# A change to a kernel

A Trainium2 kernel in raw Bass. Each change is traced through the code before it is run; then its result is given, and at the end why.

## The inputs

From the reference program:

~~~python
D_MODEL = 2048
BATCH = 1
SEQ = 256
DEPTH = 1
MIX_WIDTH = D_MODEL
SSM_WIDTH = MIX_WIDTH // 2
ATTN_WIDTH = MIX_WIDTH - SSM_WIDTH
SSM_GROUP = 16
SSM_GROUPS = SSM_WIDTH // SSM_GROUP
SSM_STATE = 64
HEAD_DIM = 64
N_HEADS = ATTN_WIDTH // HEAD_DIM
Q_BLOCK = 128
D_FF = ((8 * D_MODEL // 3 + 255) // 256) * 256
N_MOD = 6
EPS = 1e-6
DT_MIN = 1e-3
DT_MAX = 1e-1
IN_COLS = SSM_WIDTH + 3 * ATTN_WIDTH
kernel_name = "hybrid_s5_stickbreaking_adaln_block"
_drawn_inputs = setup_inputs
def setup_inputs(seed: int = 0) -> dict:
    key = jax.random.key(seed)
    ks = jax.random.split(key, 24)
    f32 = jnp.float32
    nrm = lambda k, shape, s: (jax.random.normal(k, shape, f32) * s)
    x = jax.random.normal(ks[0], (BATCH, SEQ, D_MODEL), f32)
    c = jax.random.normal(ks[1], (BATCH, D_MODEL), f32)
    w_ada = nrm(ks[2], (DEPTH, D_MODEL, N_MOD * D_MODEL), D_MODEL ** -0.5)
    b_ada = nrm(ks[3], (DEPTH, N_MOD * D_MODEL), 0.01)
    g_mix = 1.0 + nrm(ks[4], (DEPTH, D_MODEL), 0.02)
    w_in = nrm(ks[5], (DEPTH, D_MODEL, IN_COLS), D_MODEL ** -0.5)
    a_re = -0.5 + nrm(ks[6], (DEPTH, SSM_GROUPS, SSM_STATE), 0.01)
    a_im = (math.pi * jnp.arange(SSM_STATE, dtype=f32))[None, None, :] + nrm(ks[7], (DEPTH, SSM_GROUPS, SSM_STATE), 0.01)
    log_dt = jax.random.uniform(ks[8], (DEPTH, SSM_GROUPS), f32, math.log(DT_MIN), math.log(DT_MAX))
    b_re = nrm(ks[9], (DEPTH, SSM_GROUPS, SSM_STATE, SSM_GROUP), (2 * SSM_GROUP) ** -0.5)
    b_im = nrm(ks[10], (DEPTH, SSM_GROUPS, SSM_STATE, SSM_GROUP), (2 * SSM_GROUP) ** -0.5)
    c_re = nrm(ks[11], (DEPTH, SSM_GROUPS, SSM_GROUP, SSM_STATE), SSM_STATE ** -0.5)
    c_im = nrm(ks[12], (DEPTH, SSM_GROUPS, SSM_GROUP, SSM_STATE), SSM_STATE ** -0.5)
    d_skip = nrm(ks[13], (DEPTH, SSM_GROUPS, SSM_GROUP), 1.0)
    w_glu = nrm(ks[14], (DEPTH, SSM_WIDTH, SSM_WIDTH), SSM_WIDTH ** -0.5)
    q_gain = 1.0 + nrm(ks[15], (DEPTH, HEAD_DIM), 0.02)
    k_gain = 1.0 + nrm(ks[16], (DEPTH, HEAD_DIM), 0.02)
    g_ssm_out = 1.0 + nrm(ks[17], (DEPTH, SSM_WIDTH), 0.02)
    g_attn_out = 1.0 + nrm(ks[18], (DEPTH, ATTN_WIDTH), 0.02)
    w_out = nrm(ks[19], (DEPTH, MIX_WIDTH, D_MODEL), MIX_WIDTH ** -0.5)
    g_ffn = 1.0 + nrm(ks[20], (DEPTH, D_MODEL), 0.02)
    w_gate = nrm(ks[21], (DEPTH, D_MODEL, D_FF), D_MODEL ** -0.5)
    w_up = nrm(ks[22], (DEPTH, D_MODEL, D_FF), D_MODEL ** -0.5)
    w_down = nrm(ks[23], (DEPTH, D_FF, D_MODEL), D_FF ** -0.5)
    return {"x": x, "c": c, "w_ada": w_ada, "b_ada": b_ada, "g_mix": g_mix, "w_in": w_in,
            "a_re": a_re, "a_im": a_im, "log_dt": log_dt, "b_re": b_re, "b_im": b_im,
            "c_re": c_re, "c_im": c_im, "d_skip": d_skip, "w_glu": w_glu,
            "q_gain": q_gain, "k_gain": k_gain, "g_ssm_out": g_ssm_out, "g_attn_out": g_attn_out,
            "w_out": w_out, "g_ffn": g_ffn, "w_gate": w_gate, "w_up": w_up, "w_down": w_down}
def setup_inputs(seed=0):
    import zlib
    import numpy as np
    out = dict(_drawn_inputs(seed))
    spreads = {}
    factors = {'b_ada': 3.413,
     'g_mix': 5.591,
     'a_re': 8.0,
     'q_gain': 8.0,
     'k_gain': 8.0,
     'g_ssm_out': 7.675,
     'g_attn_out': 7.515,
     'g_ffn': 4.33}
    for name, (base, spread) in spreads.items():
        noise = np.random.default_rng([zlib.crc32(name.encode()), seed]).standard_normal(out[name].shape)
        drawn = base * np.exp(spread * noise) if base else spread * noise
        out[name] = __import__('jax').numpy.asarray(drawn.astype(out[name].dtype))
    for name, factor in factors.items():
        out[name] = (out[name] * factor).astype(out[name].dtype)
    return out
~~~

## The kernel

This version passes the check below. Parts that the changes do not touch are left out, as marked.

~~~python
import math
from contextlib import ExitStack
import numpy as np
import concourse.bass as bass
from concourse import mybir
P = 128
D = 2048
T = 256
KD = D // P
SW = 1024
KS = SW // P
GROUPS, GH, NS = 64, 16, 64
ST = GROUPS * NS // P
DH = 64
FF = 5632
KF = FF // P
NMOD = 6 * D
EPS = 1e-6
TC = 128
NC = T // TC
CK, CW = 2, 512
RAW, SPL, ADA = 8, 4, 4
FB = CW // P
IN_B, IN_C = 4 * SW // CW, KD // CK
GLU_B, GLU_C = SW // CW, KS // CK
OUT_B, OUT_C = D // CW, KD // CK
UP_B, UP_C = 2 * FF // CW, KD // CK
DN_B, DN_C = D // CW, KF // CK
# ... lines 29 to 32 left out
ALL_C = DN_C0 + DN_B * DN_C
# ... lines 34 to 37 left out
ADA_G = NMOD // CW
ADA_C = KD // CK
ADA_IN0 = 2 * D // CW
ADA_MID0 = ADA_IN0 + IN_B
ADA_UP0 = ADA_MID0 + 4
def build(nc, a):
    f32, f32r, bf16, i32 = mybir.dt.float32, mybir.dt.float32r, mybir.dt.bfloat16, mybir.dt.int32
    ALU, ACT, AX = mybir.AluOpType, mybir.ActivationFunctionType, mybir.AxisListType
    ds = bass.ds
    def chunks(w):
        return w.rearrange("(c t p) n -> c p t n", t=CK, p=P)
# ... lines 49 to 52 left out
    with ctx:
        def sb(name, shape, dt=f32):
            return ctx.enter_context(nc.sbuf_tensor(name, shape, dt))
        def sem(name):
            return ctx.enter_context(nc.semaphore(name))
        raw = sb("raw", [P, RAW, CK, CW])
        hi = sb("hi", [P, SPL, CK, CW], f32r)
        lo = sb("lo", [P, SPL, CK, CW], f32r)
        resid = sb("resid", [P, KD, T])
        xs_at = (nc.sbuf_base + 31) // 32 * 32
        xs = sb("xs", [P, KD, 2 * T], f32r)
        ar_at = (nc.sbuf_base + 31) // 32 * 32
# ... lines 65 to 72 left out
        vec1 = sb("vec1", [P, P])
        vec2 = sb("vec2", [P, 106])
        mods = sb("mods", [P, NMOD // P])
        a_mix = sb("a_mix", [P, KD])
        a_ffn = sb("a_ffn", [P, KD])
        cs = sb("cs", [P, KD])
# ... lines 79 to 82 left out
        def over(name, base, at, shape, dt=f32):
            return nc.alloc_sbuf_tensor_at(name, shape, dt, offset=base + 4 * at)
        tabs = over("tabs", ar_at, 0, [P, 2, ST, TC])
        uqkv = over("uqkv", ar_at, 8192, [P, 32, T])
        b_bar = over("b_bar", ar_at, 16384, [P, 2, ST, GH])
        ada_acc = over("ada_acc", ar_at, 17408, [P, 2, CW])
        ada_raw = over("ada_raw", ar_at, 18432, [P, ADA, CK, CW])
        x_tok = over("x_tok", ar_at, 8192, [P, 2, D])
        x_n = over("x_n", ar_at, 8192, [P, KD, T])
        b_raw = over("b_raw", ar_at, 12288, [P, 2, ST, GH])
        rows = over("rows", ar_at, 13312, [P, 2, P])
        ldt = over("ldt", ar_at, 13568, [P, GROUPS])
        tiny = over("tiny", ar_at, 13632, [P, 24, ST])
        tiny_i = over("tiny_i", ar_at, 14400, [P, ST], i32)
        nrm = over("nrm", ar_at, 14432, [P, T])
        sqx = over("sqx", ar_at, 14720, [P, 2, 2, T])
        ptmp = over("ptmp", xs_at, 0, [P, 2, ST, TC // 2])
        ptiny = over("ptiny", xs_at, 4096, [P, 3, ST])
        btmp = over("btmp", xs_at, 4224, [P, 2, ST, GH])
        c_raw = over("c_raw", xs_at, 0, [P, KS, 2, NS])
        bx = over("bx", xs_at, 1024, [P, 2, 4, 2, GH])
        cx = over("cx", xs_at, 1280, [P, 2, 2, NS])
# ... lines 105 to 125 left out
        acc = ctx.enter_context(nc.psum_tensor("acc", [P, 8, 512], f32))
        def ps(bank, lo_=0, n=512):
            return acc[:, bank, lo_:lo_ + n]
        rows_in, x_in, b_in, c_in, out_done = sem("rows_in"), sem("x_in"), sem("b_in"), sem("c_in"), sem("out_done")
        raw_full = [sem(f"raw_full{s}") for s in range(RAW)]
        ada_full = [sem(f"ada_full{s}") for s in range(ADA)]
        hi_ready, lo_ready = sem("hi_ready"), sem("lo_ready")
        chunk_done = sem("chunk_done")
        acc_ready = sem("acc_ready")
        acc_free = sem("acc_free")
        ada_mac, ada_sum, mod_ready = sem("ada_mac"), sem("ada_sum"), sem("mod_ready")
        cols_ready = sem("cols_ready")
        dve_const = sem("dve_const")
        rows_t, vec_ready, cs_ready, lam_ready = sem("rows_t"), sem("vec_ready"), sem("cs_ready"), sem("lam_ready")
        dve_chain, pool_chain, act_chain = sem("dve_chain"), sem("pool_chain"), sem("act_chain")
        tab_ready, bbar_ready = sem("tab_ready"), sem("bbar_ready")
        xt_ps, xt_ready, sqx_ready, ssx_ready = sem("xt_ps"), sem("xt_ready"), sem("sqx_ready"), sem("ssx_ready")
        sqx_used, rx_ready = sem("sqx_used"), sem("rx_ready")
        xf_ready, xhi_ready, xlo_ready = sem("xf_ready"), sem("xhi_ready"), sem("xlo_ready")
# ... lines 145 to 164 left out
        def store(eng, b):
            for i in range(2):
                eng.wait_ge(ot_ready, 2 * b + i + 3)
                eng.dma_start(a["out"][i * P:(i + 1) * P, b * CW:(b + 1) * CW], out_s[:, b % 2, i, :]).then_inc(out_done, 16)
        @block.sync
        def _(sp_):
            def weights(first_chunk, k, slot, src, cols):
                sp_.dma_start(raw[:, slot, :, cols[0]:cols[1]], src).then_inc(raw_full[slot], 16)
            def ada_chunk(chunk, c, s, group, wait=True):
                if wait:
                    sp_.wait_ge(ada_mac, CK * (chunk - ADA) + CK)
                sp_.dma_start(ada_raw[:, s, :, :], w_ada[c, :, :, ds(group * CW, CW)]).then_inc(ada_full[s], 16)
            def row(i, at, n, src):
                sp_.dma_start(rows[at:at + n, i, :], src).then_inc(rows_in, 16)
            row(0, 0, 96, a["b_ada"].rearrange("(r c) -> r c", c=P))
            row(0, 96, 16, a["c"].rearrange("(r c) -> r c", c=P))
# ... lines 181 to 190 left out
                              ).then_inc(rows_in, 16)
            sp_.dma_start(ldt[:, :], a["log_dt"].rearrange("(o n) -> o n", o=1).to_broadcast([P, GROUPS])
                          ).then_inc(rows_in, 16)
            for c in range(ADA_C):
                ada_chunk(c, c, c % ADA, 0, wait=c >= ADA)
            for i in range(2):
                sp_.dma_start(x_tok[:, i, :], a["x"][i * P:(i + 1) * P, :]).then_inc(x_in, 16)
            for i, name in enumerate(("b_re", "b_im")):
                sp_.dma_start(b_raw[:, i, :, :], a[name].rearrange("(t g) n h -> (g n) t h", g=2)).then_inc(b_in, 16)
            with sp_.Fori(1, ADA_IN0) as g:
                for c in range(ADA_C):
                    ada_chunk(g * ADA_C + c, c, c % ADA, g)
            for c in range(IN_C):
                sp_.dma_start(raw[:, c, :, :], w_in[c, :, :, 0:CW]).then_inc(raw_full[c], 16)
                ada_chunk(ADA_IN0 * ADA_C + c, c, c % ADA, ADA_IN0)
            with sp_.Fori(1, IN_B) as b:
                for c in range(IN_C):
                    sp_.wait_ge(lo_ready, b * IN_C + c - RAW + 1)
                    sp_.dma_start(raw[:, c, :, :], w_in[c, :, :, ds(b * CW, CW)]).then_inc(raw_full[c], 16)
                    ada_chunk((b + ADA_IN0) * ADA_C + c, c, c % ADA, b + ADA_IN0)
            for c in range(GLU_B * GLU_C):
                sp_.wait_ge(lo_ready, GLU_C0 + c - RAW + 1)
                sp_.dma_start(raw[:, c % RAW, :, :],
                              w_glu[c % GLU_C, :, :, (c // GLU_C) * CW:(c // GLU_C + 1) * CW]).then_inc(raw_full[c % RAW], 16)
            sp_.wait_ge(chunk_done, SPL + GLU_C0)
            for i, name in enumerate(("c_re", "c_im")):
                sp_.dma_start(c_raw[:, :, i, :], a[name].rearrange("(f g) h n -> (g h) f n", f=KS)).then_inc(c_in, 16)
            with sp_.Fori(0, 4) as g:
                for c in range(ADA_C):
                    ada_chunk((g + ADA_MID0) * ADA_C + c, c, c % ADA, g + ADA_MID0)
            for n in range(OUT_B * OUT_C):
                b, c = divmod(n, OUT_C)
                sp_.wait_ge(lo_ready, OUT_C0 + n - RAW + 1)
                sp_.dma_start(raw[:, c, :, :], w_out[(c + KS // CK) % OUT_C, :, :, b * CW:(b + 1) * CW]).then_inc(raw_full[c], 16)
            def up_block(b):
                for c in range(UP_C):
                    sp_.wait_ge(lo_ready, b * UP_C + (UP_C0 + c - RAW + 1))
                    for w, cols in ((w_gate, (0, 256)), (w_up, (256, 512))):
                        sp_.dma_start(raw[:, c, :, cols[0]:cols[1]], w[c, :, :, ds(b * 256, 256)]).then_inc(raw_full[c], 16)
            with sp_.Fori(0, 4) as g:
                for half in range(2):
                    up_block(g * 2 + half)
                    for c in range(ADA_C // 2 * half, ADA_C // 2 * (half + 1)):
                        ada_chunk((g + ADA_UP0) * ADA_C + c, c, c % ADA, g + ADA_UP0)
            with sp_.Fori(8, UP_B) as b:
                up_block(b)
            for b in range(DN_B):
# ... lines 238 to 246 left out
        def _(pool):
            n = [0]
            def link(ins):
                n[0] += 1
                ins.then_inc(pool_chain, 1)
                pool.wait_ge(pool_chain, n[0])
# ... lines 253 to 274 left out
                link(g.memset(eps[:, i:i + 1], v))
            g.memset(eps[:, 4:5], 1.5).then_inc(cols_ready, 1)
            pool.wait_ge(lam_ready, 1)
            cosp, sinp = tabs[:, 0, :, :], tabs[:, 1, :, :]
            def unit(j):
                c_, s_ = cosp[:, :, j], sinp[:, :, j]
                t0, t1 = ptiny[:, 0, :], ptiny[:, 1, :]
                link(g.tensor_tensor(t0, c_, c_, ALU.mult))
                link(g.tensor_tensor(t1, s_, s_, ALU.mult))
                link(g.tensor_tensor(t0, t0, t1, ALU.add))
                link(g.tensor_scalar(t0, t0, -0.5, 1.5, ALU.mult, ALU.add))
                link(g.tensor_tensor(c_, c_, t0, ALU.mult))
                link(g.tensor_tensor(s_, s_, t0, ALU.mult))
            link(g.tensor_copy(cosp[:, :, 0], tiny[:, 0, :]))
            link(g.tensor_copy(sinp[:, :, 0], tiny[:, 1, :]))
            unit(0)
            w = 1
            while w < TC:
                def col(x):
                    return x[:, :, w - 1:w].to_broadcast([P, ST, w])
                p0, p1 = ptmp[:, 0, :, 0:w], ptmp[:, 1, :, 0:w]
                c0, s0, c1, s1 = cosp[:, :, 0:w], sinp[:, :, 0:w], cosp[:, :, w:2 * w], sinp[:, :, w:2 * w]
                link(g.tensor_tensor(p0, c0, col(cosp), ALU.mult))
                link(g.tensor_tensor(p1, s0, col(sinp), ALU.mult))
                link(g.tensor_tensor(c1, p0, p1, ALU.subtract))
                link(g.tensor_tensor(p0, c0, col(sinp), ALU.mult))
                link(g.tensor_tensor(p1, s0, col(cosp), ALU.mult))
                link(g.tensor_tensor(s1, p0, p1, ALU.add))
                w *= 2
                unit(w - 1)
            g.tensor_copy(ptiny[:, 2, :], ptiny[:, 0, :]).then_inc(tab_ready, 1)
            pool.wait_ge(b_in, 32)
            f_re = tiny[:, 2, :].unsqueeze(2).to_broadcast([P, ST, GH])
            f_im = tiny[:, 3, :].unsqueeze(2).to_broadcast([P, ST, GH])
            b0, b1 = btmp[:, 0, :, :], btmp[:, 1, :, :]
            link(g.tensor_tensor(b0, b_raw[:, 0, :, :], f_re, ALU.mult))
            link(g.tensor_tensor(b1, b_raw[:, 1, :, :], f_im, ALU.mult))
            link(g.tensor_tensor(b_bar[:, 0, :, :], b0, b1, ALU.subtract))
            link(g.tensor_tensor(b0, b_raw[:, 1, :, :], f_re, ALU.mult))
            link(g.tensor_tensor(b1, b_raw[:, 0, :, :], f_im, ALU.mult))
            g.tensor_tensor(b_bar[:, 1, :, :], b0, b1, ALU.add).then_inc(bbar_ready, 1)
            def low(value, slot, s):
                pool.wait_ge(hi_ready, value + 1)
                g.tensor_tensor(lo[:, s, :, :], raw[:, slot, :, :], hi[:, s, :, :].bitcast(f32), ALU.subtract).then_inc(lo_ready, 1)
            with pool.Fori(0, IN_B) as b:
                for c in range(IN_C):
# ... lines 321 to 351 left out
        def _(act):
            s = nc.scalar
            n = [0]
            def link(ins):
                n[0] += 1
                ins.then_inc(act_chain, 1)
                act.wait_ge(act_chain, n[0])
            def high(value, c, full):
                act.wait_ge(raw_full[c], full)
                act.wait_ge(chunk_done, value + 1)
                s.activation(hi[:, c % SPL, :, :], raw[:, c, :, :], ACT.Copy).then_inc(hi_ready, 1)
# ... lines 363 to 428 left out
            def square(j, src):
                if j >= 1:
                    act.wait_ge(msq_used, j)
                s.activation(msq[:, :, :], src, ACT.Square).then_inc(msq_ready, 1)
# ... lines 433 to 463 left out
            UP_FULL = 16 * (UP_C0 // RAW)
            def hidden_silu(blk):
                act.wait_ge(acc_free, blk * FB + (FB + UP_B0 * FB + 2))
                s.activation(act_tmp[:, :, :], ps(4), ACT.Silu).then_inc(g_act, 1)
            def hidden_high(blk, tile):
                act.wait_ge(h_prod, blk + 1)
                act.wait_ge(cols_ready, 2)
                s.activation(hid[:, tile, 0:T], act_tmp[:, :, :], ACT.Copy).then_inc(hid_hi, 1)
# ... lines 472 to 482 left out
            DN_FULL = UP_FULL + 32 * UP_B
            def out_copy(b):
                for i in range(2):
                    act.wait_ge(ot_ps, 2 * b + i + 5)
                    if b >= 2:
                        act.wait_ge(out_done, 32 * (b - 1))
                    s.activation(out_s[:, b % 2, i, :], ps(6 + i), ACT.Copy).then_inc(ot_ready, 1)
# ... lines 490 to 497 left out
        def _(pe):
# ... lines 499 to 503 left out
            def chunk(value, c, rhs, blk=None, last=False):
                pe.wait_ge(lo_ready, value + 1)
                for f in range(FB):
                    if blk is not None:
                        pe.wait_ge(acc_free, blk * FB + f + 1)
                    for t in range(CK):
                        w_ = slice(f * P, (f + 1) * P)
                        mm(ps(f), hi[:, c % SPL, t, w_], rhs(t, 2 * T), start=blk is not None and t == 0, stop=False)
                        ins = mm(ps(f, 0, T), lo[:, c % SPL, t, w_], rhs(t, T), start=False, stop=last and t == CK - 1)
                    if last and f < FB - 1:
                        ins.then_inc(acc_ready, 1)
                ins.then_inc(chunk_done, 1)
            def of(src, kt):
                return lambda t, n: src[:, kt + t, 0:n]
            def mod_group(g, mid=0):
                pe.wait_ge(ada_mac, g * (CK * ADA_C) + CK * ADA_C)
                for j in range(FB):
                    for q in range(2):
                        ins = mm(ps(7, j, 1), ada_acc[:, q, j * P:(j + 1) * P], ones[:, 0:1], start=q == 0, stop=q == 1)
                ins.then_inc(ada_sum, 1)
            pe.wait_ge(cols_ready, 1)
            pe.wait_ge(rows_in, 16 * 12)
# ... lines 526 to 530 left out
            def x_squares(j):
                pe.wait_ge(sqx_ready, j + 1)
                for q in range(2):
                    ins = mm(ps(4, 0, T), ones[:, :], sqx[:, j % 2, q, :], start=j + q == 0, stop=j == KD // 2 - 1 and q == 1)
                ins.then_inc(ssx_ready if j == KD // 2 - 1 else sqx_used, 1)
# ... lines 536 to 542 left out
                ins.then_inc(xt_ps, 1)
                if j >= 2:
                    x_squares(j - 2)
            x_squares(KD // 2 - 2)
            x_squares(KD // 2 - 1)
            mod_group(0)
            with pe.Fori(1, ADA_IN0) as g:
                pe.wait_ge(mod_ready, g)
                mod_group(g)
            pe.wait_ge(xlo_ready, 4)
            with pe.Fori(0, IN_B) as b:
                for c in range(IN_C):
                    chunk(b * IN_C + c, c, of(xs, 2 * c), blk=b if c == 0 else None, last=c == IN_C - 1)
                pe.wait_ge(mod_ready, b + ADA_IN0)
                mod_group(b + ADA_IN0)
            pe.wait_ge(acc_free, FB + IN_B * FB)
            pe.wait_ge(tab_ready, 1)
            def bu(par, i, ft):
                pe.wait_ge(bu_used, ft * 4 + (i + 1))
                r = slice(32 * i, 32 * i + 32)
                for q in range(2):
                    ins = mm(ps(4 + i % 2, q * T, T), bc[r, par, q, :], u_st[r, par, :], start=q == 0, stop=True, skip_group_check=True)
                ins.then_inc(bu_ready, 1)
            def c_y(par, i, ft):
                pe.wait_ge(rem_ready, ft * 4 + (i + 1))
                for q in range(4):
                    ins = mm(acc[32 * i:32 * i + 32, 6, 0:T], bc[:, par, 2 + q // 2, 32 * i:32 * i + 32], rem[:, q, :],
                             start=q == 0, stop=q == 3)
                ins.then_inc(rem_used, 1)
# ... lines 572 to 581 left out
            def keep(h, ft):
                pe.wait_ge(sp_ready, ft * 2 + (h + 1))
                mm(ps(h, 0, 256), neg_tri[:, :], sp[:, 0:2, :], start=False, stop=False, skip_group_check=True)
                mm(ps(h, P, P), neg_ones[:, :], sp[:, 2, :], start=False, stop=False, skip_group_check=True)
                mm(ps(h, 256, P), neg_tri[:, :], sp[:, 2, :], start=False, stop=True, skip_group_check=True).then_inc(zs_ready, 1)
            def values(h, ft):
                hr = slice(DH * h, DH * h + DH)
                pe.wait_ge(w_ready, ft * 2 + (h + 3))
                mm(acc[hr, 3, 0:T], v_t[:, 0, hr], w_t[:, 0:2, :], start=True, stop=False)
                mm(acc[hr, 3, P:T], v_t[:, 1, hr], w_t[:, 2, :], start=False, stop=True).then_inc(av_ready, 1)
            pe.sem_inc(w_ready, 2)
            with pe.Fori(0, KS // 2) as pair:
                for par in range(2):
                    ft = pair * 2 + par
                    pe.wait_ge(bcx_ready, ft * 4 + 4)
                    for q in range(2):
                        nc.tensor.transpose(ps(2, q * P, P), bx[:, q, :, :, :].rearrange("p i g h -> p (i g h)"), ident[:, :])
                    for q in range(2):
# ... lines 600 to 623 left out
                    c_y(par, 3, ft)
                    keep(1, ft)
                    values(1, ft)
                pe.wait_ge(mod_ready, pair + ADA_MID0)
                mod_group(pair + ADA_MID0)
            def sum_sq(bank, j, j0):
                pe.wait_ge(msq_ready, j0 + j + 1)
                for q in range(2):
                    ins = mm(ps(bank, 0, T), ones[:, :], msq[:, q, :], start=j + q == 0, stop=j == 3 and q == 1)
                ins.then_inc(msq_used, 1)
# ... lines 634 to 657 left out
            def up_block(b):
                for c in range(UP_C):
                    chunk(b * UP_C + (UP_C0 + c), c, of(xs, 2 * c), blk=b + UP_B0 if c == 0 else None, last=c == UP_C - 1)
# ... lines 661 to 663 left out
            for c in range(UP_C):
                chunk(UP_C + UP_C0 + c, c, of(xs, 2 * c), blk=UP_B0 + 1 if c == 0 else None, last=c == UP_C - 1)
            pe.wait_ge(mod_ready, ADA_UP0)
            mod_group(ADA_UP0)
            with pe.Fori(1, 4) as g:
                up_block(g * 2)
                up_block(g * 2 + 1)
                pe.wait_ge(mod_ready, g + ADA_UP0)
                mod_group(g + ADA_UP0)
            with pe.Fori(8, UP_B) as b:
                up_block(b)
            def rows_out(b, par):
                pe.wait_ge(o_ready, b + 1)
                pe.wait_ge(ot_ready, b * 2 + 2)
                for i in range(2):
                    for f in range(FB):
                        ins = nc.tensor.transpose(ps(6 + i, f * P, P), h_out[:, par, f, i * P:(i + 1) * P], ident[:, :])
                    ins.then_inc(ot_ps, 1)
# ... lines 682 to 691 left out
        def _(dve):
            v = nc.vector
            n = [0]
            def link(ins):
                n[0] += 1
                ins.then_inc(dve_chain, 1)
                dve.wait_ge(dve_chain, n[0])
# ... lines 699 to 703 left out
            def ada_kt(chunk_, c, full, t, first):
                kt = CK * c + t
                if t == 0:
                    dve.wait_ge(ada_full[c % ADA], full)
                src, col, dst = ada_raw[:, c % ADA, t, :], cs[:, kt:kt + 1], ada_acc[:, kt % 2, :]
                if first:
                    v.tensor_scalar(dst, src, col, None, ALU.mult).then_inc(ada_mac, 1)
                else:
                    dve.wait_ge(ada_mac, chunk_ * CK + (t - 1))
                    v.scalar_tensor_tensor(dst, src, col, dst, ALU.mult, ALU.add).then_inc(ada_mac, 1)
            def ada_chunks(g, c0, c1):
                if c0 == 0 and not (isinstance(g, int) and g == 0):
                    dve.wait_ge(ada_sum, g)
                for c in range(c0, c1):
                    for t in range(CK):
                        ada_kt(g * ADA_C + c, c, g * (16 * ADA_C // ADA) + 16 * (c // ADA + 1), t, c == 0)
            def ada_mods(g):
                dve.wait_ge(ada_sum, g + 1)
                dve.wait_ge(cs_ready, 1)
                v.tensor_tensor(mods[:, ds(g * FB, FB)], vec1[:, ds(g * FB, FB)], ps(7, 0, FB), ALU.add).then_inc(mod_ready, 1)
            dve.wait_ge(vec_ready, 2)
            tn = [4]
            def new():
                tn[0] += 1
                assert tn[0] <= 24
                return tiny[:, tn[0] - 1, :]
            def ts(o, i_, s1, s2, o1, o2):
                link(v.tensor_scalar(o, i_, s1, s2, o1, o2))
            def tt(o, i0, i1, op):
                link(v.tensor_tensor(o, i0, i1, op))
            def stt(o, i0, s1, i1, o1, o2):
                link(v.scalar_tensor_tensor(o, i0, s1, i1, o1, o2))
            MAGIC = 12582912.0
# ... lines 737 to 803 left out
            def newton(r, scratch, total, e):
                link(v.scalar_tensor_tensor(scratch, total, e, r, ALU.add, ALU.mult))
                link(v.tensor_tensor(scratch, scratch, r, ALU.mult))
                link(v.tensor_scalar(scratch, scratch, -0.5, 1.5, ALU.mult, ALU.add))
                return v.tensor_tensor(r, r, scratch, ALU.mult)
            ada_chunks(0, 0, ADA_C)
            ada_mods(0)
            dve.wait_ge(rx_ready, 1)
            link(newton(rstd[:, :], nrm[:, :], ps(4, 0, T), D * EPS))
            dve.wait_ge(ssx_ready, 1)
            for j in range(4):
                link(v.tensor_tensor(x_n[:, 4 * j:4 * j + 4, :], resid[:, 4 * j:4 * j + 4, :],
                                     rstd[:, :].unsqueeze(1).to_broadcast([P, 4, T]), ALU.mult))
            with dve.Fori(1, ADA_IN0) as g:
                ada_chunks(g, 0, ADA_C)
                ada_mods(g)
            dve.wait_ge(mod_ready, ADA_IN0)
            def modulate(dst, gain, scale):
                link(v.tensor_scalar(dst, gain, math.sqrt(D), None, ALU.mult, ALU.bypass))
                link(v.scalar_tensor_tensor(dst, scale, 1.0, dst, ALU.add, ALU.mult))
            modulate(a_mix[:, :], vec1[:, 112:128], mods[:, KD:2 * KD])
            dve.wait_ge(bbar_ready, 1)
            for j in range(5):
                if j < 4:
                    for kt in range(4 * j, 4 * j + 4):
                        v.tensor_scalar(x_n[:, kt, :], x_n[:, kt, :], a_mix[:, kt:kt + 1], mods[:, kt:kt + 1],
                                        ALU.mult, ALU.add).then_inc(xf_ready if kt % 4 == 3 else dve_const, 1)
                if j:
                    dve.wait_ge(xhi_ready, j)
                    sl = slice(4 * j - 4, 4 * j)
                    v.tensor_tensor(xs[:, sl, T:2 * T], x_n[:, sl, :], xs[:, sl, 0:T].bitcast(f32), ALU.subtract).then_inc(xlo_ready, 1)
            def bank_wait(f, blk, end_chunk):
                if f < FB - 1:
                    dve.wait_ge(acc_ready, blk * (FB - 1) + (f + 1))
                else:
                    dve.wait_ge(chunk_done, end_chunk + SPL)
            def halves(bank):
                return ps(bank).rearrange("p (h t) -> p t h", h=2)
            with dve.Fori(0, IN_B) as b:
                ada_chunks(b + ADA_IN0, 0, ADA_C)
                for f in range(FB):
                    bank_wait(f, b, b * IN_C + IN_C)
                    dve.wait_ge(cs_ready, 1)
                    v.tensor_reduce(uqkv[:, ds(b * FB + f, 1), :].rearrange("p o t -> p (o t)"), halves(f), AX.X, ALU.add).then_inc(acc_free, 1)
                ada_mods(b + ADA_IN0)
# ... lines 849 to 852 left out
            NCH = 15
            def s5_tile(ft, i):
                tile = ft * 4 + i
                base = tile * NCH
                k = [0]
                def step(ins):
                    k[0] += 1
                    ins.then_inc(s5_chain, 1)
                def need(m):
                    dve.wait_ge(s5_chain, base + m)
                tb = [tabs[:, q, ds(tile, 1), :].rearrange("p o t -> p (o t)") for q in range(2)]
                cosb, nsinb = (x.unsqueeze(1).to_broadcast([P, NC, TC]) for x in tb)
                chunked = lambda ap: ap.rearrange("p (c t) -> p c t", c=NC)
                bre, bim = chunked(ps(4 + i % 2, 0, T)), chunked(ps(4 + i % 2, T, T))
                dm = [chunked(dem[:, q, :]) for q in range(4)]
                vre, vim = v_y[:, 0, :], v_y[:, 1, :]
                dve.wait_ge(bu_ready, tile + 1)
                step(v.tensor_tensor(dm[0], bre, cosb, ALU.mult))
                step(v.tensor_tensor(dm[1], bim, nsinb, ALU.mult))
                step(v.tensor_tensor(dm[2], bim, cosb, ALU.mult))
                v.tensor_tensor(dm[3], bre, nsinb, ALU.mult).then_inc(bu_used, 1)
                need(2)
                step(v.tensor_tensor(vre, dem[:, 0, :], dem[:, 1, :], ALU.subtract))
                dve.wait_ge(bu_used, tile + 3)
                step(v.tensor_tensor(vim, dem[:, 2, :], dem[:, 3, :], ALU.add))
                rr = decay[:, ds(tile, 1)].to_broadcast([P, TC])
                need(4)
                step(v.tensor_tensor_scan(vre[:, 0:TC], rr, vre[:, 0:TC], 0.0, ALU.mult, ALU.add))
                need(5)
                step(v.tensor_tensor_scan(vim[:, 0:TC], rr, vim[:, 0:TC], 0.0, ALU.mult, ALU.add))
                c128, s128 = tb[0][:, TC - 1:TC], tb[1][:, TC - 1:TC]
                lre, lim = vre[:, TC - 1:TC], vim[:, TC - 1:TC]
                need(6)
                step(v.tensor_scalar(carry[:, 1:2], lre, s128, None, ALU.mult, ALU.bypass))
                need(7)
                step(v.tensor_scalar(carry[:, 0:1], lim, s128, None, ALU.mult, ALU.bypass))
                need(8)
                step(v.scalar_tensor_tensor(carry[:, 3:4], lim, c128, carry[:, 1:2], ALU.mult, ALU.subtract))
                need(9)
                step(v.scalar_tensor_tensor(carry[:, 2:3], lre, c128, carry[:, 0:1], ALU.mult, ALU.add))
                need(10)
                step(v.tensor_tensor_scan(vim[:, TC:T], rr, vim[:, TC:T], carry[:, 3:4], ALU.mult, ALU.add))
                need(11)
                step(v.tensor_tensor_scan(vre[:, TC:T], rr, vre[:, TC:T], carry[:, 2:3], ALU.mult, ALU.add))
                dve.wait_ge(rem_used, tile + 1)
                yre, yim = chunked(vre), chunked(vim)
                rm = [chunked(rem[:, q, :]) for q in range(4)]
                need(12)
                step(v.tensor_tensor(rm[1], yim, nsinb, ALU.mult))
                step(v.tensor_tensor(rm[3], yim, cosb, ALU.mult))
                need(13)
                v.scalar_tensor_tensor(rm[2], yre, -1.0, nsinb, ALU.mult, ALU.mult)
                v.tensor_tensor(rm[0], yre, cosb, ALU.mult).then_inc(rem_ready, 1)
                assert k[0] == NCH, k
            dve.sem_inc(rem_used, 1)
            with dve.Fori(0, KS // 2) as pair:
                for par in range(2):
                    ft = pair * 2 + par
                    ada_chunks(pair + ADA_MID0, 4 * par, 4 * par + 4)
                    s5_tile(ft, 0)
                    dve.wait_ge(qr_ready, ft + 1)
                    v.scalar_tensor_tensor(qk_a[:, :, :], ps(3).rearrange("p (m t) -> p m t", m=2), DH * EPS, qk_r[:, :, :],
# ... lines 915 to 993 left out
            def hidden(b):
                end = b * UP_C + (UP_C0 + UP_C)
                blk = b + UP_B0
                for f in range(FB):
                    bank_wait(f, blk, end)
                    ins = v.tensor_reduce(ps(4 + f // 2, (f % 2) * T, T), halves(f), AX.X, ALU.add)
                    ins.then_inc(acc_free, 1)
                dve.wait_ge(g_act, b + 1)
                dve.wait_ge(acc_free, blk * FB + (FB + 4))
                v.tensor_tensor(act_tmp[:, :, :], ps(5).rearrange("p (m t) -> p m t", m=2), act_tmp[:, :, :], ALU.mult).then_inc(h_prod, 1)
                dve.wait_ge(hid_hi, b + 1)
                dve.wait_ge(cs_ready, 1)
                tl = ds(b * 2, 2)
                v.tensor_tensor(hid[:, tl, T:2 * T], act_tmp[:, :, :], hid[:, tl, 0:T].bitcast(f32), ALU.subtract).then_inc(hid_lo, 1)
            with dve.Fori(0, 4) as g:
                ada_chunks(g + ADA_UP0, 0, 4)
                hidden(g * 2)
                ada_chunks(g + ADA_UP0, 4, 8)
                hidden(g * 2 + 1)
                ada_mods(g + ADA_UP0)
            with dve.Fori(8, UP_B) as b:
# ... lines 1015 to 1027 left out
_VEC = ["c", "b_ada", "g_mix", "log_dt", "q_gain", "k_gain", "g_ssm_out", "g_attn_out", "g_ffn"]
_MAT = ["x", "w_ada", "w_in", "a_re", "a_im", "b_re", "b_im", "c_re", "c_im", "d_skip", "w_glu", "w_out",
        "w_gate", "w_up", "w_down"]
def kernel(**inputs):
# ... lines 1032 to 1037 left out
    for name in _VEC + _MAT:
# ... lines 1039 to 1041 left out
        args[name] = nc.dram_tensor(f"in_{name}", v.shape, _mybir.dt.from_np(v.dtype), kind="ExternalInput").ap()
    args["out"] = nc.dram_tensor("out_h", (T, D), _mybir.dt.float32, kind="ExternalOutput").ap()
# ... lines 1044 to 1047 left out
~~~

## The check

Each version is built for the chip and then run in the instruction-level simulator with its race detector on. The run must end, and the outputs must be finite and agree with the reference within bounds. A version can fail by a data race, a semaphore race, a deadlock, NaN or inf, wrong values, a read of memory that it has not written, or a refusal by the build. The simulator fills memory that was never written with NaN and refuses most reads of bytes that still belong to an earlier tile.

## Change 1, to the kernel above

~~~diff
--- before.py
+++ after.py
@@ -57,6 +57,7 @@
             return ctx.enter_context(nc.semaphore(name))
         raw = sb("raw", [P, RAW, CK, CW])
         hi = sb("hi", [P, SPL, CK, CW], f32r)
+        lo_at = (nc.sbuf_base + 31) // 32 * 32
         lo = sb("lo", [P, SPL, CK, CW], f32r)
         resid = sb("resid", [P, KD, T])
         xs_at = (nc.sbuf_base + 31) // 32 * 32
@@ -96,9 +97,10 @@
         tiny_i = over("tiny_i", ar_at, 14400, [P, ST], i32)
         nrm = over("nrm", ar_at, 14432, [P, T])
         sqx = over("sqx", ar_at, 14720, [P, 2, 2, T])
-        ptmp = over("ptmp", xs_at, 0, [P, 2, ST, TC // 2])
-        ptiny = over("ptiny", xs_at, 4096, [P, 3, ST])
-        btmp = over("btmp", xs_at, 4224, [P, 2, ST, GH])
+        ptiny = over("ptiny", ar_at, 15744, [P, 2, ST])
+        btmp = over("btmp", ar_at, 17408, [P, 2, ST, GH])
+        cos_tmp = over("cos_tmp", lo_at, 0, [P, 2, ST // 2, TC // 2])
+        sin_tmp = over("sin_tmp", lo_at, 2048, [P, 2, ST // 2, TC // 2])
         c_raw = over("c_raw", xs_at, 0, [P, KS, 2, NS])
         bx = over("bx", xs_at, 1024, [P, 2, 4, 2, GH])
         cx = over("cx", xs_at, 1280, [P, 2, 2, NS])
@@ -133,12 +135,13 @@
         chunk_done = sem("chunk_done")
         acc_ready = sem("acc_ready")
         acc_free = sem("acc_free")
-        ada_mac, ada_sum, mod_ready = sem("ada_mac"), sem("ada_sum"), sem("mod_ready")
+        ada_mac, ada_pe = sem("ada_mac"), sem("ada_pe")
+        ada_sum, mod_ready = sem("ada_sum"), sem("mod_ready")
         cols_ready = sem("cols_ready")
         dve_const = sem("dve_const")
         rows_t, vec_ready, cs_ready, lam_ready = sem("rows_t"), sem("vec_ready"), sem("cs_ready"), sem("lam_ready")
         dve_chain, pool_chain, act_chain = sem("dve_chain"), sem("pool_chain"), sem("act_chain")
-        tab_ready, bbar_ready = sem("tab_ready"), sem("bbar_ready")
+        cos_ready, sin_ready, tab_ready, bbar_ready = sem("cos_ready"), sem("sin_ready"), sem("tab_ready"), sem("bbar_ready")
         xt_ps, xt_ready, sqx_ready, ssx_ready = sem("xt_ps"), sem("xt_ready"), sem("sqx_ready"), sem("ssx_ready")
         sqx_used, rx_ready = sem("sqx_used"), sem("rx_ready")
         xf_ready, xhi_ready, xlo_ready = sem("xf_ready"), sem("xhi_ready"), sem("xlo_ready")
@@ -166,13 +169,18 @@
             for i in range(2):
                 eng.wait_ge(ot_ready, 2 * b + i + 3)
                 eng.dma_start(a["out"][i * P:(i + 1) * P, b * CW:(b + 1) * CW], out_s[:, b % 2, i, :]).then_inc(out_done, 16)
+        cosp, sinp = tabs[:, 0, :, :], tabs[:, 1, :, :]
+        DOUBLINGS = [2 ** k for k in range(TC.bit_length() - 1)]
         @block.sync
         def _(sp_):
             def weights(first_chunk, k, slot, src, cols):
                 sp_.dma_start(raw[:, slot, :, cols[0]:cols[1]], src).then_inc(raw_full[slot], 16)
-            def ada_chunk(chunk, c, s, group, wait=True):
-                if wait:
-                    sp_.wait_ge(ada_mac, CK * (chunk - ADA) + CK)
+            def ada_chunk(c, group, vector_chunks=None, tensor_chunks=None):
+                s = c % ADA
+                if vector_chunks is not None:
+                    sp_.wait_ge(ada_mac, CK * vector_chunks)
+                if tensor_chunks is not None:
+                    sp_.wait_ge(ada_pe, tensor_chunks)
                 sp_.dma_start(ada_raw[:, s, :, :], w_ada[c, :, :, ds(group * CW, CW)]).then_inc(ada_full[s], 16)
             def row(i, at, n, src):
                 sp_.dma_start(rows[at:at + n, i, :], src).then_inc(rows_in, 16)
@@ -191,23 +199,24 @@
                               ).then_inc(rows_in, 16)
             sp_.dma_start(ldt[:, :], a["log_dt"].rearrange("(o n) -> o n", o=1).to_broadcast([P, GROUPS])
                           ).then_inc(rows_in, 16)
-            for c in range(ADA_C):
-                ada_chunk(c, c, c % ADA, 0, wait=c >= ADA)
             for i in range(2):
                 sp_.dma_start(x_tok[:, i, :], a["x"][i * P:(i + 1) * P, :]).then_inc(x_in, 16)
+            for c in range(ADA_C):
+                ada_chunk(c, 0, tensor_chunks=c - ADA + 1 if c >= ADA else None)
             for i, name in enumerate(("b_re", "b_im")):
                 sp_.dma_start(b_raw[:, i, :, :], a[name].rearrange("(t g) n h -> (g n) t h", g=2)).then_inc(b_in, 16)
             with sp_.Fori(1, ADA_IN0) as g:
                 for c in range(ADA_C):
-                    ada_chunk(g * ADA_C + c, c, c % ADA, g)
+                    ada_chunk(c, g, tensor_chunks=g * ADA_C + (c - ADA + 1))
             for c in range(IN_C):
                 sp_.dma_start(raw[:, c, :, :], w_in[c, :, :, 0:CW]).then_inc(raw_full[c], 16)
-                ada_chunk(ADA_IN0 * ADA_C + c, c, c % ADA, ADA_IN0)
+            for c in range(ADA_C):
+                ada_chunk(c, ADA_IN0, vector_chunks=c - ADA + 1 if c >= ADA else None, tensor_chunks=ADA_IN0 * ADA_C)
             with sp_.Fori(1, IN_B) as b:
                 for c in range(IN_C):
                     sp_.wait_ge(lo_ready, b * IN_C + c - RAW + 1)
                     sp_.dma_start(raw[:, c, :, :], w_in[c, :, :, ds(b * CW, CW)]).then_inc(raw_full[c], 16)
-                    ada_chunk((b + ADA_IN0) * ADA_C + c, c, c % ADA, b + ADA_IN0)
+                    ada_chunk(c, b + ADA_IN0, vector_chunks=b * ADA_C + (c - ADA + 1))
             for c in range(GLU_B * GLU_C):
                 sp_.wait_ge(lo_ready, GLU_C0 + c - RAW + 1)
                 sp_.dma_start(raw[:, c % RAW, :, :],
@@ -217,7 +226,7 @@
                 sp_.dma_start(c_raw[:, :, i, :], a[name].rearrange("(f g) h n -> (g h) f n", f=KS)).then_inc(c_in, 16)
             with sp_.Fori(0, 4) as g:
                 for c in range(ADA_C):
-                    ada_chunk((g + ADA_MID0) * ADA_C + c, c, c % ADA, g + ADA_MID0)
+                    ada_chunk(c, g + ADA_MID0, IN_B * ADA_C, g * ADA_C + (ADA_IN0 * ADA_C + c - ADA + 1))
             for n in range(OUT_B * OUT_C):
                 b, c = divmod(n, OUT_C)
                 sp_.wait_ge(lo_ready, OUT_C0 + n - RAW + 1)
@@ -231,7 +240,7 @@
                 for half in range(2):
                     up_block(g * 2 + half)
                     for c in range(ADA_C // 2 * half, ADA_C // 2 * (half + 1)):
-                        ada_chunk((g + ADA_UP0) * ADA_C + c, c, c % ADA, g + ADA_UP0)
+                        ada_chunk(c, g + ADA_UP0, g * ADA_C + (IN_B * ADA_C + c - ADA + 1), (ADA_IN0 + 4) * ADA_C)
             with sp_.Fori(8, UP_B) as b:
                 up_block(b)
             for b in range(DN_B):
@@ -275,7 +284,6 @@
                 link(g.memset(eps[:, i:i + 1], v))
             g.memset(eps[:, 4:5], 1.5).then_inc(cols_ready, 1)
             pool.wait_ge(lam_ready, 1)
-            cosp, sinp = tabs[:, 0, :, :], tabs[:, 1, :, :]
             def unit(j):
                 c_, s_ = cosp[:, :, j], sinp[:, :, j]
                 t0, t1 = ptiny[:, 0, :], ptiny[:, 1, :]
@@ -288,31 +296,18 @@
             link(g.tensor_copy(cosp[:, :, 0], tiny[:, 0, :]))
             link(g.tensor_copy(sinp[:, :, 0], tiny[:, 1, :]))
             unit(0)
-            w = 1
-            while w < TC:
-                def col(x):
-                    return x[:, :, w - 1:w].to_broadcast([P, ST, w])
-                p0, p1 = ptmp[:, 0, :, 0:w], ptmp[:, 1, :, 0:w]
-                c0, s0, c1, s1 = cosp[:, :, 0:w], sinp[:, :, 0:w], cosp[:, :, w:2 * w], sinp[:, :, w:2 * w]
-                link(g.tensor_tensor(p0, c0, col(cosp), ALU.mult))
-                link(g.tensor_tensor(p1, s0, col(sinp), ALU.mult))
-                link(g.tensor_tensor(c1, p0, p1, ALU.subtract))
-                link(g.tensor_tensor(p0, c0, col(sinp), ALU.mult))
-                link(g.tensor_tensor(p1, s0, col(cosp), ALU.mult))
-                link(g.tensor_tensor(s1, p0, p1, ALU.add))
-                w *= 2
-                unit(w - 1)
-            g.tensor_copy(ptiny[:, 2, :], ptiny[:, 0, :]).then_inc(tab_ready, 1)
-            pool.wait_ge(b_in, 32)
-            f_re = tiny[:, 2, :].unsqueeze(2).to_broadcast([P, ST, GH])
-            f_im = tiny[:, 3, :].unsqueeze(2).to_broadcast([P, ST, GH])
-            b0, b1 = btmp[:, 0, :, :], btmp[:, 1, :, :]
-            link(g.tensor_tensor(b0, b_raw[:, 0, :, :], f_re, ALU.mult))
-            link(g.tensor_tensor(b1, b_raw[:, 1, :, :], f_im, ALU.mult))
-            link(g.tensor_tensor(b_bar[:, 0, :, :], b0, b1, ALU.subtract))
-            link(g.tensor_tensor(b0, b_raw[:, 1, :, :], f_re, ALU.mult))
-            link(g.tensor_tensor(b1, b_raw[:, 0, :, :], f_im, ALU.mult))
-            g.tensor_tensor(b_bar[:, 1, :, :], b0, b1, ALU.add).then_inc(bbar_ready, 1)
+            for k, w in enumerate(DOUBLINGS):
+                pool.sem_inc(cos_ready, 1)
+                for h in range(2):
+                    hs = slice(ST // 2 * h, ST // 2 * (h + 1))
+                    cn, sn = (x[:, hs, w - 1:w].to_broadcast([P, ST // 2, w]) for x in (cosp, sinp))
+                    p0, p1 = cos_tmp[:, 0, :, 0:w], cos_tmp[:, 1, :, 0:w]
+                    link(g.tensor_tensor(p0, cosp[:, hs, 0:w], cn, ALU.mult))
+                    link(g.tensor_tensor(p1, sinp[:, hs, 0:w], sn, ALU.mult))
+                    link(g.tensor_tensor(cosp[:, hs, w:2 * w], p0, p1, ALU.subtract))
+                pool.wait_ge(sin_ready, 2 * (k + 1))
+                unit(2 * w - 1)
+            pool.sem_inc(tab_ready, 1)
             def low(value, slot, s):
                 pool.wait_ge(hi_ready, value + 1)
                 g.tensor_tensor(lo[:, s, :, :], raw[:, slot, :, :], hi[:, s, :, :].bitcast(f32), ALU.subtract).then_inc(lo_ready, 1)
@@ -515,8 +510,15 @@
                 ins.then_inc(chunk_done, 1)
             def of(src, kt):
                 return lambda t, n: src[:, kt + t, 0:n]
-            def mod_group(g, mid=0):
-                pe.wait_ge(ada_mac, g * (CK * ADA_C) + CK * ADA_C)
+            def ada_direct(g, c, col, first=False):
+                pe.wait_ge(ada_full[c % ADA], g * (16 * ADA_C // ADA) + 16 * (c // ADA + 1))
+                for t in range(CK):
+                    for j in range(FB):
+                        ins = mm(acc[:, 7, ds(col + j, 1)], ada_raw[:, c % ADA, t, j * P:(j + 1) * P], cs[:, CK * c + t:CK * c + t + 1],
+                                 start=first and t + j == 0, stop=c == ADA_C - 1 and t == CK - 1, skip_group_check=True)
+                ins.then_inc(ada_pe, 1)
+            def mod_group(g, vector_group):
+                pe.wait_ge(ada_mac, vector_group * (CK * ADA_C) + CK * ADA_C)
                 for j in range(FB):
                     for q in range(2):
                         ins = mm(ps(7, j, 1), ada_acc[:, q, j * P:(j + 1) * P], ones[:, 0:1], start=q == 0, stop=q == 1)
@@ -543,18 +545,21 @@
                 ins.then_inc(xt_ps, 1)
                 if j >= 2:
                     x_squares(j - 2)
+                if j == 0:
+                    pe.wait_ge(cs_ready, 1)
+                ada_direct(0, j, 0, first=j == 0)
             x_squares(KD // 2 - 2)
             x_squares(KD // 2 - 1)
-            mod_group(0)
             with pe.Fori(1, ADA_IN0) as g:
-                pe.wait_ge(mod_ready, g)
-                mod_group(g)
+                for c in range(ADA_C):
+                    ada_direct(g, c, g * FB)
+            pe.sem_inc(ada_sum, ADA_IN0)
             pe.wait_ge(xlo_ready, 4)
             with pe.Fori(0, IN_B) as b:
                 for c in range(IN_C):
                     chunk(b * IN_C + c, c, of(xs, 2 * c), blk=b if c == 0 else None, last=c == IN_C - 1)
                 pe.wait_ge(mod_ready, b + ADA_IN0)
-                mod_group(b + ADA_IN0)
+                mod_group(b + ADA_IN0, b)
             pe.wait_ge(acc_free, FB + IN_B * FB)
             pe.wait_ge(tab_ready, 1)
             def bu(par, i, ft):
@@ -593,6 +598,12 @@
             with pe.Fori(0, KS // 2) as pair:
                 for par in range(2):
                     ft = pair * 2 + par
+                    if par == 0:
+                        pe.wait_ge(mod_ready, pair + ADA_MID0)
+                    for c in range(4 * par, 4 * par + 4):
+                        ada_direct(pair + ADA_MID0, c, 0, first=c == 0)
+                    if par == 1:
+                        pe.sem_inc(ada_sum, 1)
                     pe.wait_ge(bcx_ready, ft * 4 + 4)
                     for q in range(2):
                         nc.tensor.transpose(ps(2, q * P, P), bx[:, q, :, :, :].rearrange("p i g h -> p (i g h)"), ident[:, :])
@@ -624,8 +635,6 @@
                     c_y(par, 3, ft)
                     keep(1, ft)
                     values(1, ft)
-                pe.wait_ge(mod_ready, pair + ADA_MID0)
-                mod_group(pair + ADA_MID0)
             def sum_sq(bank, j, j0):
                 pe.wait_ge(msq_ready, j0 + j + 1)
                 for q in range(2):
@@ -664,12 +673,12 @@
             for c in range(UP_C):
                 chunk(UP_C + UP_C0 + c, c, of(xs, 2 * c), blk=UP_B0 + 1 if c == 0 else None, last=c == UP_C - 1)
             pe.wait_ge(mod_ready, ADA_UP0)
-            mod_group(ADA_UP0)
+            mod_group(ADA_UP0, IN_B)
             with pe.Fori(1, 4) as g:
                 up_block(g * 2)
                 up_block(g * 2 + 1)
                 pe.wait_ge(mod_ready, g + ADA_UP0)
-                mod_group(g + ADA_UP0)
+                mod_group(g + ADA_UP0, g + IN_B)
             with pe.Fori(8, UP_B) as b:
                 up_block(b)
             def rows_out(b, par):
@@ -711,12 +720,12 @@
                 else:
                     dve.wait_ge(ada_mac, chunk_ * CK + (t - 1))
                     v.scalar_tensor_tensor(dst, src, col, dst, ALU.mult, ALU.add).then_inc(ada_mac, 1)
-            def ada_chunks(g, c0, c1):
-                if c0 == 0 and not (isinstance(g, int) and g == 0):
+            def ada_chunks(g, vector_group, c0, c1):
+                if c0 == 0:
                     dve.wait_ge(ada_sum, g)
                 for c in range(c0, c1):
                     for t in range(CK):
-                        ada_kt(g * ADA_C + c, c, g * (16 * ADA_C // ADA) + 16 * (c // ADA + 1), t, c == 0)
+                        ada_kt(vector_group * ADA_C + c, c, g * (16 * ADA_C // ADA) + 16 * (c // ADA + 1), t, c == 0)
             def ada_mods(g):
                 dve.wait_ge(ada_sum, g + 1)
                 dve.wait_ge(cs_ready, 1)
@@ -806,23 +815,30 @@
                 link(v.tensor_tensor(scratch, scratch, r, ALU.mult))
                 link(v.tensor_scalar(scratch, scratch, -0.5, 1.5, ALU.mult, ALU.add))
                 return v.tensor_tensor(r, r, scratch, ALU.mult)
-            ada_chunks(0, 0, ADA_C)
-            ada_mods(0)
             dve.wait_ge(rx_ready, 1)
             link(newton(rstd[:, :], nrm[:, :], ps(4, 0, T), D * EPS))
             dve.wait_ge(ssx_ready, 1)
             for j in range(4):
                 link(v.tensor_tensor(x_n[:, 4 * j:4 * j + 4, :], resid[:, 4 * j:4 * j + 4, :],
                                      rstd[:, :].unsqueeze(1).to_broadcast([P, 4, T]), ALU.mult))
-            with dve.Fori(1, ADA_IN0) as g:
-                ada_chunks(g, 0, ADA_C)
-                ada_mods(g)
-            dve.wait_ge(mod_ready, ADA_IN0)
+            for k, w in enumerate(DOUBLINGS):
+                dve.wait_ge(cos_ready, k + 1)
+                for h in range(2):
+                    hs = slice(ST // 2 * h, ST // 2 * (h + 1))
+                    cn, sn = (x[:, hs, w - 1:w].to_broadcast([P, ST // 2, w]) for x in (cosp, sinp))
+                    p0, p1 = sin_tmp[:, 0, :, 0:w], sin_tmp[:, 1, :, 0:w]
+                    if k + h:
+                        dve.wait_ge(sin_ready, 2 * k + h)
+                    link(v.tensor_tensor(p0, cosp[:, hs, 0:w], sn, ALU.mult))
+                    link(v.tensor_tensor(p1, sinp[:, hs, 0:w], cn, ALU.mult))
+                    v.tensor_tensor(sinp[:, hs, w:2 * w], p0, p1, ALU.add).then_inc(sin_ready, 1)
+            dve.wait_ge(ada_sum, ADA_IN0)
+            link(v.tensor_tensor(mods[:, 0:ADA_IN0 * FB], vec1[:, 0:ADA_IN0 * FB], ps(7, 0, ADA_IN0 * FB), ALU.add))
+            dve.sem_inc(mod_ready, ADA_IN0)
             def modulate(dst, gain, scale):
                 link(v.tensor_scalar(dst, gain, math.sqrt(D), None, ALU.mult, ALU.bypass))
                 link(v.scalar_tensor_tensor(dst, scale, 1.0, dst, ALU.add, ALU.mult))
             modulate(a_mix[:, :], vec1[:, 112:128], mods[:, KD:2 * KD])
-            dve.wait_ge(bbar_ready, 1)
             for j in range(5):
                 if j < 4:
                     for kt in range(4 * j, 4 * j + 4):
@@ -832,6 +848,17 @@
                     dve.wait_ge(xhi_ready, j)
                     sl = slice(4 * j - 4, 4 * j)
                     v.tensor_tensor(xs[:, sl, T:2 * T], x_n[:, sl, :], xs[:, sl, 0:T].bitcast(f32), ALU.subtract).then_inc(xlo_ready, 1)
+            dve.wait_ge(b_in, 32)
+            f_re = tiny[:, 2, :].unsqueeze(2).to_broadcast([P, ST, GH])
+            f_im = tiny[:, 3, :].unsqueeze(2).to_broadcast([P, ST, GH])
+            b0, b1 = btmp[:, 0, :, :], btmp[:, 1, :, :]
+            link(v.tensor_tensor(b0, b_raw[:, 0, :, :], f_re, ALU.mult))
+            link(v.tensor_tensor(b1, b_raw[:, 1, :, :], f_im, ALU.mult))
+            link(v.tensor_tensor(b_bar[:, 0, :, :], b0, b1, ALU.subtract))
+            link(v.tensor_tensor(b0, b_raw[:, 1, :, :], f_re, ALU.mult))
+            link(v.tensor_tensor(b1, b_raw[:, 0, :, :], f_im, ALU.mult))
+            v.tensor_tensor(b_bar[:, 1, :, :], b0, b1, ALU.add).then_inc(bbar_ready, 1)
+            dve.wait_ge(bbar_ready, 1)
             def bank_wait(f, blk, end_chunk):
                 if f < FB - 1:
                     dve.wait_ge(acc_ready, blk * (FB - 1) + (f + 1))
@@ -840,7 +867,7 @@
             def halves(bank):
                 return ps(bank).rearrange("p (h t) -> p t h", h=2)
             with dve.Fori(0, IN_B) as b:
-                ada_chunks(b + ADA_IN0, 0, ADA_C)
+                ada_chunks(b + ADA_IN0, b, 0, ADA_C)
                 for f in range(FB):
                     bank_wait(f, b, b * IN_C + IN_C)
                     dve.wait_ge(cs_ready, 1)
@@ -908,7 +935,6 @@
             with dve.Fori(0, KS // 2) as pair:
                 for par in range(2):
                     ft = pair * 2 + par
-                    ada_chunks(pair + ADA_MID0, 4 * par, 4 * par + 4)
                     s5_tile(ft, 0)
                     dve.wait_ge(qr_ready, ft + 1)
                     v.scalar_tensor_tensor(qk_a[:, :, :], ps(3).rearrange("p (m t) -> p m t", m=2), DH * EPS, qk_r[:, :, :],
@@ -1006,9 +1032,9 @@
                 tl = ds(b * 2, 2)
                 v.tensor_tensor(hid[:, tl, T:2 * T], act_tmp[:, :, :], hid[:, tl, 0:T].bitcast(f32), ALU.subtract).then_inc(hid_lo, 1)
             with dve.Fori(0, 4) as g:
-                ada_chunks(g + ADA_UP0, 0, 4)
+                ada_chunks(g + ADA_UP0, g + IN_B, 0, 4)
                 hidden(g * 2)
-                ada_chunks(g + ADA_UP0, 4, 8)
+                ada_chunks(g + ADA_UP0, g + IN_B, 4, 8)
                 hidden(g * 2 + 1)
                 ada_mods(g + ADA_UP0)
             with dve.Fori(8, UP_B) as b:
~~~

### Trace

1. The diff, in order.
- `lo_at` marks the start of `lo`. `cos_tmp` and `sin_tmp` overlay it. `ptiny` moves to `ar_at` 15744 and `btmp` to 17408. `ptmp` goes.
- New semaphores are `ada_pe`, `cos_ready` and `sin_ready`.
- Sync: `ada_chunk` waits on `ada_mac` and/or `ada_pe`, and the `x_tok` loads move ahead of ada group 0.
- Pool: the table doubling keeps the cosine half, and the `b_bar` work leaves.
- PE: `ada_direct` accumulates groups 0..7 and 16..19 in bank 7. `pe.sem_inc(ada_sum, ...)` reports them, and `mod_group` takes a vector group number.
- DVE: the sine half, one add for mods 0..31, and the `b_bar` work arrive. The vector ada groups become 8..15 and 20..23.

2. Overlays.
- `cos_tmp` is 2*16*64 = 2048 words at 0, and `sin_tmp` is the same at 2048. `lo` holds 4*2*512 = 4096 words, so both fit.
- `ptiny` covers 15744..15807. `sqx` ends at 14720 + 1024 = 15744, and `b_bar` starts at 16384.
- `btmp` covers 17408..18431, exactly `ada_acc`, ending where `ada_raw` starts.
- Does `uqkv` overwrite `ptiny` early? Word 15744 lies in `uqkv` row 29, written in IN block 7. That needs `lo_ready` from `low`, which Pool issues after its linked `unit` calls.
- Does `low` overwrite live `sin_tmp`? Pool first passes `pool.wait_ge(sin_ready, 14)` at k=6, after the last DVE add. `cos_tmp` is covered by Pool's own links.
- `ada_acc` is first written after `dve.wait_ge(bbar_ready, 1)`, so `btmp` is dead by then.

3. Doubling.
- k=0, w=1: `unit(0)` is linked, so `cos_ready` = 1 follows its completion. Pool writes cosine column 1 while DVE writes sine column 1, and both read only column 0.
- Pool waits `sin_ready` 2, then `unit(1)` rescales column 1, and only then does `cos_ready` reach 2.
- At k=3 DVE waits 4, reads columns 0..7 and writes 8..15.
- At k=6, w=64, columns 64..127 are written, Pool waits 14, and `unit(127)` links before `tab_ready`.
- Can DVE overwrite its scratch while an add reads it? `dve.wait_ge(sin_ready, 2 * k + h)` requires each earlier add to be complete. The two multiplies are linked.
- The Pool increments here follow completed, waited-on instructions, so the sequencer form is harmless.

4. `b_bar` on DVE.
- `b_raw` is covered by `b_in` 32, and `tiny` 2 and 3 were DVE values for `lam_ready`.
- The dropped early `bbar_ready` wait protected `xs` from `ptmp` and `btmp`, which no longer live there. `b_raw` dies before `uqkv` row 16 is written.

5. Sync counts, with ADA_C = 8, ADA_IN0 = 8, ADA_MID0 = 16 and ADA_UP0 = 20.
- Group 0, c=4 waits `ada_pe` 1, which is chunk 0 consumed. Group 1, c=0 waits 5, which is chunk 4 consumed. Group 7, c=7 waits 60.
- Group 8 waits 64 tensor chunks, and c=4 also waits one vector chunk, `ada_mac` 2. Group 9, c=0 waits five vector chunks, 10.
- Group 16 waits all 64 vector chunks, and c=4 waits `ada_pe` 65. Group 20 waits `ada_pe` 96, and c=0 asks for 61 vector chunks.
- `ada_full` thresholds are 32g + 16 or + 32 on either consumer, matching two loads per slot per group.
- Is there a cycle? `x_tok` now loads before PE needs ada chunk 0. Sync's GLU loads ask for `lo_ready` at most GLU_C0, so they precede the mid groups. No cycle shows in the printed code. Where ACT places `cs_ready` relative to the x evacuation is left out.

6. Direct product values.
- Stationary `ada_raw[:, s, t, j*128:...]` is [128,128] and moving `cs` is [128,1]. The result is a [128,1] column at g*4+j, which is the wanted dot product.
- Only the first matmul of group 0 has `start`. The Trainium skill's PSUM page says it clears the bank's written bits, and later matmuls overwrite where the bit is clear and add where it is set. Columns 1..31 therefore begin by overwriting.
- Mid groups restart at c=0, with `mod_ready` ordering them after the previous DVE read.
- Whether left-out transposes use bank 7 in between is not visible.

7. Semaphore values for `ada_sum` and `mod_ready`.
- PE adds 8 at once, then `mod_group` brings 16 through groups 8..15. The pair increments reach 20, and groups 20..23 reach 24.
- DVE waits `ada_sum` 8, links the add, and then raises `mod_ready` to 8. Group 8 asks for 8 on both sides.
- `mod_group(ADA_UP0, IN_B)` waits 8*16+16 = 144, equal to nine vector groups. The values agree.

8. What does the first `ada_sum` prove?
- The last writers are `ada_direct(7, 7, 28)`: eight matmuls to columns 28..31, the final one with `ins.then_inc(ada_pe, 1)`. The next PE line after the loop is `pe.sem_inc(ada_sum, ADA_IN0)`.
- No `pe.wait_ge(ada_pe, 64)` stands between them. The increment is a separate sequencer instruction, not attached to a matmul.
- The Trainium skill's PSUM page states that such an instruction waits only for earlier ones to be dispatched, so it can fire while a matmul is in flight. It names this as unsafe before an engine read.
- DVE then does `dve.wait_ge(ada_sum, ADA_IN0)` and reads `ps(7, 0, ADA_IN0 * FB)`, the same bank and all quadrants.
- Is another DVE wait able to cover it? `rx_ready` and `ssx_ready` precede groups 1..7, `sin_ready` and `cos_ready` do not involve PE, and DVE never waits on `ada_pe`. Nothing closes it.
- The removed `mod_group(g)` calls attached the increment, `ins.then_inc(ada_sum, 1)`, to the last matmul, which did order the read.

9. The mid groups repeat it. At par=1, `pe.sem_inc(ada_sum, 1)` follows `ada_direct(..., 7, 0)` with no wait. The DVE call of `ada_mods` for those groups is in left-out lines, but its body waits `ada_sum` and reads `ps(7, 0, FB)`. The older `pe.sem_inc(w_ready, 2)` and `dve.sem_inc(rem_used, 1)` only grant starting credit, so they lend no support here. `dve.sem_inc(mod_ready, ADA_IN0)` follows a linked add and is sound.

10. Weighing. The overlays, doubling, slot counts and deadlock checks close on printed lines, apart from the left-out bank and ACT order. The unordered pair is the PE write and DVE read of bank 7 around `pe.sem_inc(ada_sum, ADA_IN0)`, first met at mods 0..31 and again in each mid group. With the race detector on, the forecast is a data race. The residual doubt is whether the simulator treats a PE sequencer increment as following its matmuls.

Verdict before the run: it fails with a data race (chance of passing: 36 in 100).

### Result

The version failed with a data race.

~~~text
PsumBankConflict: PSUM bank conflict (core 0): DVE READ(acc) and the earlier PE WRITE(acc) both use PSUM bank 7, partitions 0-31, and nothing orders them: the earlier instruction is PE instruction #562 and engine DVE is only synchronized with PE instructions through #530.
Prior Instruction I-2655 :  PE Matmult out=[dt.float32@acc_set:R[PE_tmp_2584][[4096, 128], [1, 1]]] in=[dt.float32@cs_set+15:[[16, 128], [1, 1]], dt.float32@ada_raw_53_set+3968:[[4096, 128], [1, 128]]] start_tensor_calc=False stop_tensor_calc=True tile_size=(128, 128) tile_position=(0, 0)  update:S[ada_pe]++1
Current Instruction I-5731 : DVE TensorTensor wait:S[ada_sum]>=8 out=[dt.float32@mods_set:[[96, 128], [1, 32]]] in=[dt.float32@vec1_set:[[128, 128], [1, 32]], dt.float32@acc_set+3584:[[4096, 128], [1, 32]]] op=AluOpType.add  update:S[dve_chain]++1
~~~

## Trying a fix

Step 8 found this: PE instruction #562 is the final `ada_direct` matmul (`S[ada_pe]++1`), and DVE's add of 32 columns waits only for `S[ada_sum]>=8`, ordering PE through #530. Each `pe.sem_inc` on `ada_sum` gets completion first; step 9's mid-group twin gets the same.

~~~diff
--- before.py
+++ after.py
@@ -554,4 +554,5 @@
                 for c in range(ADA_C):
                     ada_direct(g, c, g * FB)
+            pe.wait_ge(ada_pe, ADA_IN0 * ADA_C)
             pe.sem_inc(ada_sum, ADA_IN0)
             pe.wait_ge(xlo_ready, 4)
@@ -604,4 +605,5 @@
                         ada_direct(pair + ADA_MID0, c, 0, first=c == 0)
                     if par == 1:
+                        pe.wait_ge(ada_pe, pair * ADA_C + (ADA_IN0 * ADA_C + ADA_C))
                         pe.sem_inc(ada_sum, 1)
                     pe.wait_ge(bcx_ready, ft * 4 + 4)
~~~

PE now raises `ada_sum` only after `ada_pe` reaches 64, then 72, 80, 88 and 96. Each count is supplied by matmuls already issued, so neither wait can deadlock, and later increments follow the wait. DVE thereby inherits completion of every bank 7 write. The remaining risk is hidden: mid groups now accumulate across a whole pair, and a left-out use of bank 7 there could conflict or clear written bits. That keeps the chance short of certain. Chance of passing: 77 in 100.

The patched version passed the check.

The run confirms that both waits pass the check, though it was not made on a chip. The first cures the reported conflict at its source. The second was not tested alone, and the mid-group read it guards rests on a left-out `ada_mods` call, so it may add order already there. A mid group's direct products run from the start of `par` 0 to the start of `par` 1, not across the whole pair as the try says. PE gives up issuing past each wait before its direct products finish. For the first, a DVE wait for `ada_pe` 64 before the add would also serve.

## Why change 1 failed

The Trainium skill's PSUM page gives the rule: a sequencer increment waits only for dispatch of earlier instructions, so it is no completion signal. In the passing kernel, `ins.then_inc(ada_sum, 1)` in `mod_group` sat on the last matmul itself. On a chip (not run) the same page makes the unordered read harmful: it can read incomplete sums, and overlapping access to one bank and quadrant raises `PSUM_COLLISION` with wrong data.

The trace in hindsight. The trace's forecast was right, and step 8 decided it. Recounted and holding: 4096 words fill `lo`, `ptiny` ends at 15807, `ada_mac` 144 is nine groups of 16, and `ada_sum` ends at 24.

Step 5 rested on left-out ACT order for `cs_ready`, step 6 on left-out bank use, and step 9 on a left-out `ada_mods` call. The failure settles the closing doubt about sequencer increments. The patched version ends within bounds, so the check meets no deadlock or wrong value in it.

Step 9's claim that the mid groups repeat the fault, which step 10 takes over, is not shown: the message names only the first conflict. Step 9 did not ask whether a DVE wait on a later PE matmul, such as `bu_ready` in `s5_tile`, comes before the left-out `ada_mods` call and already orders the read.

To carry over. When a change replaces an increment attached to the last matmul by a separate `sem_inc` on the same engine, check that something else still orders the matmul's completion before the read, for example a wait, ahead of the `sem_inc` or in the reader, on a semaphore that this matmul or a later one on the same engine itself raises, or a drain that carries the increment.
